# FFN PSUM bank pairing, start-up ordering of the norm and lambda work, and full-height low-part score matmuls in the two-layer trunk kernel

A Trainium2 kernel in Tile, reviewed for correctness before it was run.

## The reference

~~~python
import math
import jax
import jax.numpy as jnp
from jax import lax
import numpy as np
D_MODEL = 1024
BATCH = 1
SEQ = 128
DEPTH = 2
DEC_BATCH = 1
DEC_SEQ = 512
PAST_LEN = 128
GRID_W = 64
POOL_WINDOWS = (2, 4, 8, 16)
POOL_GROUPS = 4
POOL_CH = D_MODEL // 16
POOL_WIDTH = POOL_GROUPS * POOL_CH
FNET_HEADS = 4
FNET_CH = D_MODEL // 16
FNET_WIDTH = FNET_HEADS * FNET_CH
ATTN_HEADS = 4
QK_DIM = D_MODEL // 16
V_DIM = 2 * QK_DIM
Q_WIDTH = ATTN_HEADS * 2 * QK_DIM
ATTN_WIDTH = ATTN_HEADS * V_DIM
IN_WIDTH = POOL_WIDTH + FNET_WIDTH + 2 * Q_WIDTH + ATTN_WIDTH
MIX_WIDTH = POOL_WIDTH + FNET_WIDTH + ATTN_WIDTH
IN_SPLITS = (POOL_WIDTH, POOL_WIDTH + FNET_WIDTH, POOL_WIDTH + FNET_WIDTH + Q_WIDTH, POOL_WIDTH + FNET_WIDTH + 2 * Q_WIDTH)
D_FF = 2816
N_MOD = 9
ROPE_BASE = 10000.0
ROPE_AXIS_DIM = QK_DIM // 2
Q_BLOCK = 128
ATTN_SCALE = QK_DIM ** -0.5
EPS = 1e-6
kernel_name = 'hybrid_pool_fourier_diffattn_prefix_step'
def rmsnorm(x, g):
    xf = x.astype(jnp.float32)
    y = xf * lax.rsqrt(jnp.mean(xf * xf, axis=-1, keepdims=True) + EPS)
    return (y * g.astype(jnp.float32)).astype(x.dtype)
def adaln_params(cond, ada_w, ada_b):
    m = jax.nn.silu(cond) @ ada_w + ada_b
    return m.reshape(cond.shape[:-1] + (N_MOD, D_MODEL))
def mod_norm(x, g, mod, s):
    return rmsnorm(x, g) * (1 + mod[..., 3 * s + 1, :]) + mod[..., 3 * s, :]
def swiglu(h, wi, wo):
    a, b = jnp.split(h @ wi, 2, axis=-1)
    return (jax.nn.silu(a) * b) @ wo
def multiscale_pool(p, pool_w, pool_scale):
    B, L, _ = p.shape
    pf = p.reshape(B, L, POOL_GROUPS, POOL_CH).astype(jnp.float32)
    cs = jnp.concatenate([jnp.zeros_like(pf[:, :1]), jnp.cumsum(pf, axis=1)], axis=1)
    t = np.arange(L)
    outs = []
    for g, w in enumerate(POOL_WINDOWS):
        lo = np.clip(t - w // 2, 0, L)
        hi = np.clip(t + w // 2, 0, L)
        cnt = (hi - lo).astype(np.float32)
        mean = (cs[:, hi, g] - cs[:, lo, g]) / cnt[None, :, None]
        outs.append(mean - pf[:, :, g])
    d = jnp.stack(outs, axis=2).astype(p.dtype)
    y = jnp.einsum('blgc,gcd->blgd', d, pool_w).reshape(B, L, POOL_WIDTH)
    return y * pool_scale
def fourier_mix(f, fnet_w):
    B, L, _ = f.shape
    fg = f.reshape(B, L, FNET_HEADS, FNET_CH).astype(jnp.float32)
    z = jnp.fft.fft2(fg, axes=(1, 3), norm='ortho').real.astype(f.dtype)
    return jnp.einsum('blgc,gcd->blgd', z, fnet_w).reshape(B, L, FNET_WIDTH)
def axial_rope_tables(L):
    rows = L // GRID_W
    row = jnp.repeat(jnp.arange(rows, dtype=jnp.float32), GRID_W)
    col = jnp.tile(jnp.arange(GRID_W, dtype=jnp.float32), rows)
    inv = 1.0 / (ROPE_BASE ** (jnp.arange(0, ROPE_AXIS_DIM, 2, dtype=jnp.float32) / ROPE_AXIS_DIM))
    ang_r = row[:, None] * inv[None, :]
    ang_c = col[:, None] * inv[None, :]
    return (jnp.cos(ang_r), jnp.sin(ang_r), jnp.cos(ang_c), jnp.sin(ang_c))
def _rotate(x, cos, sin):
    cos = cos[:, None, None, :]
    sin = sin[:, None, None, :]
    x1, x2 = jnp.split(x, 2, axis=-1)
    return jnp.concatenate([x1 * cos - x2 * sin, x2 * cos + x1 * sin], axis=-1)
def apply_axial_rope(x, tables):
    cos_r, sin_r, cos_c, sin_c = tables
    xf = x.astype(jnp.float32)
    xr = _rotate(xf[..., :ROPE_AXIS_DIM], cos_r, sin_r)
    xc = _rotate(xf[..., ROPE_AXIS_DIM:], cos_c, sin_c)
    return jnp.concatenate([xr, xc], axis=-1).astype(x.dtype)
def diff_attention(q, k, v, lam):
    B, Lq = q.shape[0], q.shape[1]
    nb = Lq // Q_BLOCK
    qb = jnp.moveaxis(q.reshape((B, nb, Q_BLOCK) + q.shape[2:]), 1, 0)
    def one_block(qblk):
        s = jnp.einsum('bqhcd,bkhcd->bchqk', qblk, k, preferred_element_type=jnp.float32) * ATTN_SCALE
        p = jax.nn.softmax(s, axis=-1)
        w = p[:, 0] - lam * p[:, 1]
        return jnp.einsum('bhqk,bkhd->bqhd', w.astype(v.dtype), v)
    o = lax.map(one_block, qb)
    return jnp.moveaxis(o, 0, 1).reshape((B, Lq) + v.shape[2:])
def token_mix(h, ctx_k, ctx_v, lam, lam_init, w_in, w_out, q_norm_g, k_norm_g, attn_out_g, pool_w, pool_scale, fnet_w):
    B, L, _ = h.shape
    u = h @ w_in
    p, f, q, k, v = jnp.split(u, IN_SPLITS, axis=-1)
    q = rmsnorm(q.reshape(B, L, ATTN_HEADS, 2, QK_DIM), q_norm_g)
    k = rmsnorm(k.reshape(B, L, ATTN_HEADS, 2, QK_DIM), k_norm_g)
    v = v.reshape(B, L, ATTN_HEADS, V_DIM)
    if ctx_k is None:
        o = diff_attention(q, k, v, lam)
    else:
        tables = axial_rope_tables(L)
        q = apply_axial_rope(q, tables)
        k = apply_axial_rope(k, tables)
        ck = ctx_k.reshape(ctx_k.shape[:3] + (2, QK_DIM)).astype(k.dtype)
        k_all = jnp.concatenate([ck, k], axis=1)
        v_all = jnp.concatenate([ctx_v.astype(v.dtype), v], axis=1)
        o = diff_attention(q, k_all, v_all, lam)
    o = rmsnorm(o, attn_out_g) * (1.0 - lam_init)
    mixed = jnp.concatenate([multiscale_pool(p, pool_w, pool_scale), fourier_mix(f, fnet_w), o.reshape(B, L, ATTN_WIDTH)], axis=-1)
    return mixed @ w_out, k.reshape(B, L, ATTN_HEADS, 2 * QK_DIM), v
def trunk_layer(x, mod, ctx_k, ctx_v, lam, lam_init, norm_g, ffn1_wi, ffn1_wo, ffn2_wi, ffn2_wo, w_in, w_out, q_norm_g, k_norm_g, attn_out_g, pool_w, pool_scale, fnet_w):
    h = mod_norm(x, norm_g[0], mod, 0)
    x = x + 0.5 * mod[..., 2, :] * swiglu(h, ffn1_wi, ffn1_wo)
    h = mod_norm(x, norm_g[1], mod, 1)
    y, k, v = token_mix(h, ctx_k, ctx_v, lam, lam_init, w_in, w_out, q_norm_g, k_norm_g, attn_out_g, pool_w, pool_scale, fnet_w)
    x = x + mod[..., 5, :] * y
    h = mod_norm(x, norm_g[2], mod, 2)
    x = x + 0.5 * mod[..., 8, :] * swiglu(h, ffn2_wi, ffn2_wo)
    return x, k, v
def setup_inputs(seed: int = 0) -> dict:
    key = jax.random.key(seed)
    ks = jax.random.split(key, 25)
    def nrm(i, shape, s):
        return jax.random.normal(ks[i], shape, jnp.float32) * s
    return {
        'x_prompt': nrm(0, (BATCH, SEQ, D_MODEL), 1.0),
        'x_sample': nrm(1, (DEC_BATCH, DEC_SEQ, D_MODEL), 1.0),
        'cache_k': nrm(2, (DEC_BATCH, DEPTH, PAST_LEN, ATTN_HEADS, 2 * QK_DIM), 1.0),
        'cache_v': nrm(3, (DEC_BATCH, DEPTH, PAST_LEN, ATTN_HEADS, V_DIM), 1.0),
        'c': nrm(4, (DEC_BATCH, D_MODEL), 1.0),
        'c_ctx': nrm(5, (D_MODEL,), 1.0),
        'norm_g': 1.0 + nrm(6, (DEPTH, 3, D_MODEL), 0.1),
        'ada_w': nrm(7, (DEPTH, D_MODEL, N_MOD * D_MODEL), 0.5 * D_MODEL ** -0.5),
        'ada_b': nrm(8, (DEPTH, N_MOD * D_MODEL), 0.02),
        'ffn1_wi': nrm(9, (DEPTH, D_MODEL, 2 * D_FF), D_MODEL ** -0.5),
        'ffn1_wo': nrm(10, (DEPTH, D_FF, D_MODEL), D_FF ** -0.5),
        'ffn2_wi': nrm(11, (DEPTH, D_MODEL, 2 * D_FF), D_MODEL ** -0.5),
        'ffn2_wo': nrm(12, (DEPTH, D_FF, D_MODEL), D_FF ** -0.5),
        'w_in': nrm(13, (DEPTH, D_MODEL, IN_WIDTH), D_MODEL ** -0.5),
        'w_out': nrm(14, (DEPTH, MIX_WIDTH, D_MODEL), MIX_WIDTH ** -0.5),
        'q_norm_g': 1.0 + nrm(15, (DEPTH, QK_DIM), 0.1),
        'k_norm_g': 1.0 + nrm(16, (DEPTH, QK_DIM), 0.1),
        'lam_q1': nrm(17, (DEPTH, QK_DIM), 0.1),
        'lam_k1': nrm(18, (DEPTH, QK_DIM), 0.1),
        'lam_q2': nrm(19, (DEPTH, QK_DIM), 0.1),
        'lam_k2': nrm(20, (DEPTH, QK_DIM), 0.1),
        'attn_out_g': 1.0 + nrm(21, (DEPTH, V_DIM), 0.1),
        'pool_w': nrm(22, (DEPTH, POOL_GROUPS, POOL_CH, POOL_CH), POOL_CH ** -0.5),
        'pool_scale': 1.0 + nrm(23, (DEPTH, POOL_WIDTH), 0.1),
        'fnet_w': nrm(24, (DEPTH, FNET_HEADS, FNET_CH, FNET_CH), FNET_CH ** -0.5),
    }
def reference(x_prompt, x_sample, cache_k, cache_v, c, c_ctx, norm_g, ada_w, ada_b, ffn1_wi, ffn1_wo, ffn2_wi, ffn2_wo, w_in, w_out, q_norm_g, k_norm_g, lam_q1, lam_k1, lam_q2, lam_k2, attn_out_g, pool_w, pool_scale, fnet_w):
    xp = x_prompt
    xs = x_sample
    ks_new = []
    vs_new = []
    for l in range(DEPTH):
        lam_init = 0.8 - 0.6 * math.exp(-0.3 * l)
        lam = (jnp.exp(jnp.sum(lam_q1[l].astype(jnp.float32) * lam_k1[l].astype(jnp.float32)))
               - jnp.exp(jnp.sum(lam_q2[l].astype(jnp.float32) * lam_k2[l].astype(jnp.float32))) + lam_init)
        lw = (norm_g[l], ffn1_wi[l], ffn1_wo[l], ffn2_wi[l], ffn2_wo[l], w_in[l], w_out[l],
              q_norm_g[l], k_norm_g[l], attn_out_g[l], pool_w[l], pool_scale[l], fnet_w[l])
        mod_ctx = adaln_params(c_ctx, ada_w[l], ada_b[l])
        mod_lat = adaln_params(c, ada_w[l], ada_b[l])[:, None]
        xp, k_l, v_l = trunk_layer(xp, mod_ctx, None, None, lam, lam_init, *lw)
        ks_new.append(k_l)
        vs_new.append(v_l)
        xs, _, _ = trunk_layer(xs, mod_lat, cache_k[:, l], cache_v[:, l], lam, lam_init, *lw)
    new_cache_k = jnp.stack(ks_new, axis=1)
    new_cache_v = jnp.stack(vs_new, axis=1)
    return (xp, xs, new_cache_k, new_cache_v)
_drawn_inputs = setup_inputs
def setup_inputs(seed=0):
    import zlib
    import numpy as np
    out = dict(_drawn_inputs(seed))
    spreads = {}
    factors = {'q_norm_g': 5.733,
     'lam_q1': 8.0,
     'lam_k1': 7.757,
     'lam_q2': 2.868,
     'lam_k2': 8.0,
     'attn_out_g': 2.683,
     'pool_scale': 2.994}
    for name, (base, spread) in spreads.items():
        noise = np.random.default_rng([zlib.crc32(name.encode()), seed]).standard_normal(out[name].shape)
        drawn = base * np.exp(spread * noise) if base else spread * noise
        out[name] = jnp.asarray(drawn.astype(out[name].dtype))
    for name, factor in factors.items():
        out[name] = (out[name] * factor).astype(out[name].dtype)
    return out
~~~

## The kernel before

This version passed the check below.

Parts that the change does not touch are left out, as marked.

~~~python
import math
from collections import deque
import numpy as np
import concourse.bass as bass
import concourse.tile as tile
from concourse import mybir
from concourse.masks import make_identity
F32 = mybir.dt.float32
F32R = mybir.dt.float32r
I32 = mybir.dt.int32
AF = mybir.ActivationFunctionType
ALU = mybir.AluOpType
AX = mybir.AxisListType
D = 1024
L = 2
NLAT = 512
NCTX = 128
NT = NLAT + NCTX
DFF = 2816
NFF = DFF // 128
KD = D // 128
EPS = 1e-6
FFG = (4, 2, 4, 4, 4, 4)
FIRST = 4
SLOT = 2048
NSLOT = 8
USE = {
# ... lines 28 to 31 left out
PADW = 672
ADA_AT = (1, 5)
ON_POOL = (
# ... lines 35 to 37 left out
NORM_KS = ((), (), (), ((0, 1), ()), ((2, 3), ()), ((4, 5), ()), ((6, 7), ()), ((), (0, 1)))
# ... lines 39 to 44 left out
MIX, FFN = Geo(256, 128), Geo(320, 80)
CH = (slice(0, 64), slice(64, 128))
QV, VV, INV = 0, 1280, 2816
FFU = 2 * NFF + sum(g * KD // 8 for g in FFG)
MXU = 12 + 4 + 2 + 6
LAYER_U = 2 * FFU + MXU
class Conv:
    def __init__(self, key, units, src, prep=None, frees=(), n=512, early=False):
        self.key, self.units, self.src, self.prep, self.frees, self.n = key, units, src, prep, frees, n
        self.early, self.at = early, None
class Kernel:
    def __init__(self, tc, A):
        self.tc, self.nc, self.A = tc, tc.nc, A
    def slot(self, shape, dtype, name):
        i = self.freeslots.popleft()
        t = self.pool.tile(shape, dtype, name=name, tag=f"s{i}")
# ... lines 61 to 63 left out
    def big(self, b):
        t = [self.pool.tile([128, n, NT], F32R, name="av", tag=f"big{b}{n}") for n in (6, 2)]
        return lambda i: t[i // 6][:, i % 6, :]
    def psum(self, name="ps"):
        return self.pp.tile([128, 2, 512], F32, name=name, tag="ps")
# ... lines 69 to 153 left out
    def w_dma(self):
        while self.loads and self.rawfree and self.loads[0] not in self.raws:
            u, i = self.loads.popleft(), self.rawfree.popleft()
            if i < 5:
                tag = f"raw{i}" if i < 3 else f"ada{4 - i}"
                raw = self.rawp.tile([128, 1024], F32, name="raw", tag=tag, bufs=1)[:]
# ... lines 160 to 164 left out
            self.raws[u] = (i, raw, self.now)
    def w_split(self, force=False):
        nc = self.nc
        if not self.convs:
# ... lines 169 to 201 left out
        if rec[1] == 2:
            rec[3] = True
            self.open = None
        self.w_prep(c)
        src = c.src([self.raws[u][1] for u in c.units])
        nc.scalar.activation(hi, src, AF.Copy)
        nc.gpsimd.tensor_tensor(lo, src, hi.bitcast(F32), op=ALU.subtract)
        for u in c.frees:
            i = self.raws.pop(u)[0]
            if i in self.rawon:
                self.rawfree.append(i)
# ... lines 213 to 217 left out
        if self.convs and self.convs[0].early and not self.hold:
            if all(u in self.raws and self.raws[u][2] + 2 <= self.now for u in self.convs[0].units):
                self.w_prep(self.convs[0])
        return True
    def w_prep(self, c):
        if c.prep:
# ... lines 224 to 229 left out
    def more_raws(self, ids):
# ... lines 231 to 233 left out
        if 5 in ids:
            self.sc_lent = True
            self.scraw = self.pool.tile([128, 2, 1024], F32, name="scraw", tag="sc")
        for i in ids:
# ... lines 238 to 254 left out
    def w_get(self):
        if not self.wready:
            assert self.w_split(True)
        return self.wready.popleft()
    def w_done(self, rec):
# ... lines 260 to 265 left out
    def block(self, key):
        while key not in self.ready:
            assert self.w_split(True), (key, self.convs[0].key)
        return self.ready[key]
    def block_free(self, key):
        self.w_done(self.ready.pop(key)[0])
    def ada_load(self):
        while self.ada_todo and self.ada_free and not self.ada_stop:
# ... lines 274 to 276 left out
            if buf == "sc":
                t = self.pool.tile([128, 2, 1024], F32, name="ada", tag="sc")
                self.nc.sync.dma_start(out=t[:], in_=src.rearrange("n p k -> p n k"))
                w = [t[:, i, :] for i in range(2)]
            else:
                w = []
                for i, (pool, tag) in enumerate(((self.rawp, "ada0"), (self.pool, "big12"))):
                    t = pool.tile([128, 1024], F32, name="ada", tag=tag, bufs=1)
# ... lines 285 to 287 left out
    def ada_burst(self, pairs):
# ... lines 289 to 300 left out
        row = self.sp.tile([128, 128], F32, name="arow", tag="arow", bufs=1)
# ... lines 302 to 337 left out
    def ada_tick(self):
        self.ada_rest()
        if self.sc_lent and not any(i in self.rawon or self.raw_busy(i) for i in (5, 6)):
            self.sc_lent = False
            self.ada_free.append("sc")
        if self.ada_two and "two" not in self.ada_free and not any(r[3] == "two" for r in self.ada_raw):
# ... lines 344 to 357 left out
    def mm3(self, out, w, x, start, stop):
        mm = self.nc.tensor.matmul
        mm(out, w[0], x[0], start=start, stop=False)
        mm(out, w[0], x[1], start=False, stop=False)
        mm(out, w[1], x[0], start=False, stop=stop)
    def rsqrt(self, v, y, a):
        nc = self.nc
# ... lines 365 to 372 left out
    def rsqrt_pool(self, v, y, a):
        nc = self.nc
        nc.gpsimd.tensor_scalar(
            out=y.bitcast(I32), in0=v.bitcast(I32), scalar1=-0.5, scalar2=float(0x5F3759DF),
            op0=ALU.mult, op1=ALU.add,
        )
        for _ in range(3):
            nc.gpsimd.tensor_tensor(a, y, y, op=ALU.mult)
            nc.gpsimd.tensor_tensor(a, a, v, op=ALU.mult)
            nc.gpsimd.tensor_scalar(out=a, in0=a, scalar1=-0.5, scalar2=1.5, op0=ALU.mult, op1=ALU.add)
            nc.gpsimd.tensor_tensor(y, a, y, op=ALU.mult)
    def split_store(self, hi, lo, src, scale=None):
        nc = self.nc
        if scale is None:
            nc.scalar.activation(hi, src, AF.Copy)
            nc.vector.tensor_tensor(lo, src, hi.bitcast(F32), op=ALU.subtract)
        else:
            nc.scalar.activation(hi, src, AF.Identity, scale=scale)
            nc.vector.scalar_tensor_tensor(
                out=lo, in0=src, scalar=scale, in1=hi.bitcast(F32), op0=ALU.mult, op1=ALU.subtract
            )
    def ntile(self, name, n):
# ... lines 395 to 397 left out
    def sq_acc(self, g, d, eng=None):
# ... lines 399 to 404 left out
        else:
            sq = self.ntile("sq", self.geo.n[g])
            nc.scalar.activation(sq, xd, AF.Square)
            eng = eng or (nc.vector if self.geo is FFN and g == 0 and d > 4 else nc.gpsimd)
            eng.tensor_tensor(self.acc[g], sq, self.acc[g], op=ALU.add)
    def norm_ss(self, g):
# ... lines 411 to 414 left out
        for c in range(n):
            nc.tensor.matmul(
                ps[:m, 0, c : c + 1], self.acc[g][:, c * m : c * m + m], self.ones, start=True, stop=True,
            )
        v, y, a = (self.sp.tile([128, 4], F32, name=nm, tag=nm)[:m, :n] for nm in ("nv", "ny", "na"))
# ... lines 420 to 425 left out
    def norm_bc(self, g):
# ... lines 427 to 429 left out
        for c in range(w // m):
            nc.tensor.matmul(
                ps[:, 0, c * m : c * m + m], self.rtok[g][:, c : c + 1].to_broadcast([m, 128]),
                self.ident[:m, :m], start=True, stop=True,
            )
        y = self.ntile("y", w)
# ... lines 436 to 452 left out
    def new_h(self):
        self.h = [
            [self.pool.tile([128, 4, NT], F32R, name=f"h{i}{j}", tag=f"H{2 * i + j}") for j in range(2)]
# ... lines 456 to 459 left out
    def norm_lo(self, l, s, g, k, t, pieces):
        o = self.geo.half[g][0]
        for c0, c1, cond in pieces:
            hi, lo = (self.hk(i, k)[:, c0:c1] for i in range(2))
            self.nc.vector.scalar_tensor_tensor(
                out=lo, in0=t[:, c0 - o : c1 - o], scalar=self.mod(l, 3 * s, k, cond),
                in1=hi.bitcast(F32), op0=ALU.add, op1=ALU.subtract,
            )
    def norm_ks(self, l, s, g, ks, piece=0):
# ... lines 469 to 477 left out
    def hf_tile(self, g):
        if g:
            t = self.pool.tile([128, 3, 1280], F32, name="hf", tag="big16")
            self.hf[1] = [t[:, i, :] for i in range(2)]
            self.x4 = t[:, 2, :]
        else:
            self.hf[0] = [
                self.pool.tile([128, 1280], F32, name="hf", tag=f"big{i}2")[:] for i in range(2)
# ... lines 486 to 491 left out
    def xop(self, name, tag):
        t = self.pool.tile([128, 2, 1280], F32R, name=name, tag=tag)
# ... lines 494 to 496 left out
    def x_lo(self, name, src):
        hi, lo = self.X[name]
        self.nc.vector.tensor_tensor(lo, src, hi.bitcast(F32), op=ALU.subtract)
    def hf_second(self, l, s, step):
        nc = self.nc
        if step == 0:
            self.norm_ss(1)
        elif step == 1:
            self.norm_bc(1)
# ... lines 506 to 554 left out
    def down(self, l, s, pieces, nxt, get, free, ahead, rest=None):
# ... lines 556 to 559 left out
        for g in (1, 0):
            pss = {}
            for d, ks in self.late(n, ahead) if g else [(d, range(n)) for d in range(KD)]:
# ... lines 563 to 583 left out
                if g == 0:
                    if nxt is not None and nxt[1] == 1:
                        if d == 1:
                            self.ada_second(False)
                            while self.ada_raw or self.ada_todo:
                                self.now += 2
# ... lines 590 to 594 left out
                            self.new_h()
                            self.norm_ss(1)
                        elif d == 2:
                            self.norm_bc(1)
# ... lines 599 to 629 left out
    def prod(self, key, x, out, start):
        mm = self.nc.tensor.matmul
        _, w0, w1 = self.block(key)
        x0, x1 = self.X[x]
        for i, (w, v) in enumerate(((w0, x0), (w1, x0), (w0, x1))):
            for k in range(4):
                mm(
                    out, w[:, k * 128 : k * 128 + 128], v[:, k * 320 : k * 320 + 320],
                    start=start and i == k == 0, stop=i == 2 and k == 3, skip_group_check=not start,
                )
        self.block_free(key)
    def ffn(self, l, s, gate, nxt):
# ... lines 642 to 646 left out
        half = [slice(*self.geo.half[g]) for g in range(2)]
        tt, add, sub, mul = nc.vector.tensor_tensor, ALU.add, ALU.subtract, ALU.mult
        def av(n):
            aps = []
            for tag, m in [(f"s{vslots[0]}", 3), (f"s{vslots[1]}", 3), ("big02", 2), ("big12", 2)]:
                if len(aps) < 2 * n:
                    t = self.pool.tile([128, m, NT], F32R, name="av", tag=tag)
# ... lines 654 to 656 left out
        def end(n=2):
            for _ in range(min(n, len(ends))):
                ends.pop(0)()
        def gated(p, g):
            h = half[g]
            tt(p["b"][:, h], p["a"][:, h], p["b"][:, h] if g == 0 or p["early"] else p["D"], op=mul)
        def finish(p, pair):
# ... lines 664 to 668 left out
            ends.append(lambda: tt(lo, b, hi.bitcast(F32), op=sub))
        def banks(p, names):
            t = self.psum()
            for i, n in enumerate(names):
                p[n] = t[:, i, :320]
        def step(p, name, now=None, pump=99):
# ... lines 675 to 692 left out
            else:
                if name == "A11":
                    nc.scalar.activation(p["a"][:, half[0]], bank, AF.Silu)
                tt(p["b"][:, half[0]], bank, p["b"][:, half[0]], op=sub if p["neg"] else add)
                p["neg"] = False
            if now is not None:
                now()
# ... lines 700 to 704 left out
        def new(j):
            a, b = (self.tp.tile([128, PADW], F32, name=n, tag="t" + n)[:, :NT] for n in "ab")
            return {"j": j, "neg": True, "early": j < FIRST, "a": a, "b": b}
        def first():
            self.hold = True
            ps = [new(0), new(1)] + [{"j": j, "neg": True, "early": True} for j in (2, 3)]
            for p, ab in zip(ps[2:], (("y", "t"), ("acc", "sq"))):
                p["a"], p["b"] = (self.nb[n][:, :NT] for n in ab)
            def st(name, j, now=None, pump=0):
                if name == "S2":
                    banks(ps[j], "DC")
                elif name in ("S1", "S6"):
                    banks(ps[j], "A" if name == "S1" else "E")
                step(ps[j], name, now, pump)
            def last(name, j):
                st(name, j, lambda: finish(ps[j], pairs[j]))
            for j in range(2):
                st("S2", j)
                if self.hooks:
                    self.hooks.pop(0)()
                    self.pump(n=2)
            b1 = self.hf[1]
            tt(self.x4, b1[1], b1[0], op=sub)
            self.x_hi("X4", self.x4)
            if self.rtok[0] is None:
                self.norm_ss(0)
            self.prep((f, "S5", 2))
            self.prep((f, "S5", 3))
            self.x_lo("X4", self.x4)
            self.pump(n=4)
            st("S2", 2)
            self.norm_bc(0)
            self.hf_tile(0)
            b2 = self.hf[0]
            self.hf_ks(l, s, 0, range(4, 8))
            self.xop("B22", "H1")
            self.x_hi("B22", b2[1])
            self.prep((f, "S1", 0))
            st("A22", 0)
            st("S2", 3)
            self.hf_ks(l, s, 0, range(4))
            for j in range(1, FIRST):
                st("A22", j)
            self.x_lo("B22", b2[1])
            self.wcap = 6
            assert self.wslots <= 6
            vslots.extend(self.freeslots.popleft() for _ in range(2))
            x1, x3 = (
                self.pool.tile([128, 1280], F32, name="x13", tag=f"s{vslots[i]}")[:] for i in range(2)
            )
            P = self.pool.tile([128, 3, 1280], F32R, name="P", tag="big06")
            self.X["X3"] = (P[:, 0, :], P[:, 1, :])
            self.xop("X1", "H0")
            self.pump(n=2)
            tt(x3, b2[0], b2[1], op=sub)
            self.x_hi("X3", x3)
            tt(x1, b1[0], b2[1], op=add)
            (nc.gpsimd if "X7" in ON_POOL[f != (0, 0)] else nc.vector).tensor_tensor(b2[1], b1[1], b2[1], op=add)
            self.x_hi("X1", x1)
            self.x_lo("X3", x3)
            st("S5", 0)
            self.x_lo("X1", x1)
            (nc.gpsimd if "X6" in ON_POOL[f != (0, 0)] else nc.vector).tensor_tensor(b2[0], b1[0], b2[0], op=add)
            self.prep((f, "S1", 1))
            st("S5", 1)
            Q = self.pool.tile([128, 3, 1280], F32R, name="Q", tag="big16")
# ... lines 771 to 779 left out
            self.x_hi("X6", b2[0])
            self.ada_second(True)
            pairs = av(FFG[0])
            if l == s == 0:
# ... lines 784 to 810 left out
            self.pump()
            st("S7", 3)
            if l == s == 0:
                self.ada_tick()
            end()
            last("S6", 3)
            self.pump()
            end()
            self.hold = False
            self.pump()
            if self.ada_todo or s == 0:
                self.less_raws((4, 5, 6))
                self.ada_stop = False
            return pairs
        j0 = 0
        for gi, gn in enumerate(FFG):
            pairs = first() if gi == 0 else None
            for j in range(FIRST if gi == 0 else j0, j0 + gn):
                p = new(j)
                if s and j == NFF - 2:
                    self.ada_stop = True
                banks(p, "DC")
                banks(p, "AE")
                step(p, "S2")
                end(1)
                step(p, "S5")
                end()
                step(p, "A22")
                self.ada_tick()
                step(p, "A11")
                step(p, "S1")
                if l == s == 0:
                    self.ada_tick()
                step(p, "S6")
                if pairs is None:
                    pairs = av(gn)
                step(p, "S7", lambda: finish(p, pairs[j - j0]))
            end()
            pieces = [self.cut(p) for p in pairs]
            n = len(pieces)
            per = 4 // n
            def get(d):
                _, hi, lo = self.block((f, "D", (gi, d // per)))
                o = d % per * n * 128
# ... lines 855 to 860 left out
            else:
                if s == 0:
                    self.less_raws((3,))
                else:
                    self.ada_second(False)
                    while self.ada_raw:
                        self.now += 4
# ... lines 868 to 875 left out
    def mix_consts(self, l):
        nc, A = self.nc, self.A
        t = self.pool.tile([128, 2048], F32, name="mixc", tag="sc")
# ... lines 879 to 884 left out
        for i in (1, 0):
            nc.sync.dma_start(out=self.rope[i], in_=A["cs"])
            for j in range(2):
                g = self.gqk[:, 2 * i + j, :].unsqueeze(1).to_broadcast([128, 4, 64])
                nc.gpsimd.tensor_tensor(self.rope[i][:, j], self.rope[i][:, j], g, op=ALU.mult)
        nc.sync.dma_start(out=self.fblk, in_=A["fblk"][l].rearrange("t p n -> p t n"))
        self.c64 = self.tp.tile([128, PADW], F32, name="c64", tag="tb")[:, :256].rearrange("p (t n) -> p t n", t=2)
# ... lines 892 to 894 left out
    def fourier_consts(self, cw):
# ... lines 896 to 898 left out
        for ct in range(2):
            for j in range(2):
                nc.tensor.matmul(
                    ps[:, ct, j * 128 : (j + 1) * 128], self.c64[:, j, :], self.fblk[:, ct, :],
                    start=True, stop=True,
                )
        nc.scalar.copy(self.cw, ps[:, :, :256])
    def pool_windows(self, pp, inv):
        nc = self.nc
        steps = []
        def add(out, a, b, op):
            steps.append(lambda: nc.gpsimd.tensor_tensor(out(), a(), b(), op=op))
        for i in range(2):
            p = pp[i]
            bufs = {}
            def buf(n, bufs=bufs):
                if n not in bufs:
                    bufs[n] = self.tp.tile([128, PADW], F32, name="win", tag="tb")
                return bufs[n]
            src = lambda i=i: pp[i]
            lo, hi = 0, PADW
# ... lines 920 to 933 left out
            add(
                lambda p=p: p[:, 8:664], lambda buf=buf: buf(1)[:, 8:664], lambda p=p: p[:, 8:664],
                ALU.subtract,
            )
        return steps
# ... lines 939 to 959 left out
    def qk_scale(self, i, hp, ts, ahead=2):
# ... lines 961 to 963 left out
        c = 1.0 / 64 if i else 1.0
        (nc.vector if ahead == 1 else nc.gpsimd).tensor_scalar(
            out=v, in0=v, scalar1=c, scalar2=64 * c * EPS, op0=ALU.mult, op1=ALU.add
        )
        a = self.sp.tile([128, 5, 4], F32, name="sa", tag="sqa", bufs=1)[:, n, :]
# ... lines 969 to 971 left out
        r = self.sp.tile([128, 5, 4], F32, name="sr", tag="sqr", bufs=1)[:, n, :]
# ... lines 973 to 982 left out
        self.defer.append((self.tick + 2, scale))
    def flush(self, ps, every=False):
        nc = self.nc
        self.tick += 1
# ... lines 987 to 1002 left out
    def k_store(self, todo, ps):
        nc = self.nc
        ops = [
            (c, dst, ps[CH[c], j, hs])
            for j, (hp, t, _) in enumerate(todo) for c in range(2) for hs, dst in self.kdst(hp, c, t + 1)
        ]
        for c, dst, src in ops:
            nc.scalar.activation(dst[CH[c]], src, AF.Copy)
        for c, dst, src in ops:
            nc.vector.tensor_tensor(dst[CH[1 - c]], src, dst[CH[c]].bitcast(F32), op=ALU.subtract)
    def kdst(self, hp, c, j):
        both = slice(0, 2)
# ... lines 1015 to 1029 left out
    def seg_tile(self, ps, w, t):
        mm = self.nc.tensor.matmul
        self.now += 2
        for k in range(KD):
            wk = w[k // 4][:, :, k % 4, :]
            h0, h1 = (self.hk(i, k)[:, t * 128 : t * 128 + 128] for i in range(2))
            mm(ps[:, 0, :256], h0, wk[:, 0, :], start=(k == 0), stop=False)
            mm(ps[:, 0, :256], h1, wk[:, 0, :], start=False, stop=False)
            mm(ps[:, 0, :256], h0, wk[:, 1, :], start=False, stop=(k == KD - 1))
    def table(self, func):
        self.nc.scalar.activation(self.junk, self.ones, func)
# ... lines 1041 to 1061 left out
    def kqv_start(self, l, hp):
        nc, A = self.nc, self.A
        t = self.pool.tile([128, 6 * NT], F32, name="kqv", tag=f"big{hp}6")
        self.kqv.append(t)
        cols = slice(hp * 256, hp * 256 + 256)
        nc.sync.dma_start(out=self.vt(hp, 0), in_=A["cv"][l][:, cols])
        ck = self.tp.tile([128, PADW], F32, name="ck", tag="ta")[:, :256]
        nc.sync.dma_start(out=ck, in_=A["ck"][l][:, cols])
        nc.sync.dma_start(out=t[:, INV : INV + PADW], in_=A["inv"][hp])
        return ck
    def q_T(self, ps, hp, t, h):
        q = self.kqv[hp][:, QV + t * 256 + h * 128 : QV + t * 256 + h * 128 + 128]
        self.nc.tensor.transpose(ps[:, 0, 384:512], q, self.ident[:])
        self.qps = ps[:, 0, 384:512]
    def q_hi(self):
        for c in range(2):
            for o in (CH[c], CH[1 - c]):
                self.nc.scalar.activation(self.qs[o, c, :], self.qps[CH[c]], AF.Copy)
    def q_lo(self):
        for c in range(2):
            r = CH[c]
            self.nc.vector.tensor_tensor(
                self.qs[r, 2, :], self.qps[r], self.qs[r, c, :].bitcast(F32), op=ALU.subtract
            )
    def scores(self, n, hp, t, h):
        nc = self.nc
        mm = nc.tensor.matmul
        nk = 640 if t < 4 else 128
        wid = nk // 2 if t < 4 else 128
        ss = []
        for c in range(2):
            ps = self.psum("sc")
            k = self.keys(hp, c, h, t)
            r = CH[c]
            for g in range(nk // wid):
                kg = k[:, g * wid : (g + 1) * wid]
                mm(ps[:, g, :wid], self.qs[:, c, :], kg, start=True, stop=False)
                mm(ps[:, g, :wid], self.qs[r, 2, :], kg[r], start=False, stop=True)
            ss.append(ps[:, : nk // wid, :wid])
        self.ssps = ps
        if self.fin and self.fin[0][0] < n - 2:
            self.out_T(ps)
        return ss
    def softmax(self, n, hp, t, h, ss, sums):
        nc = self.nc
        nk = 640 if t < 4 else 128
        wid = nk // 2 if t < 4 else 128
        hh = 2 * hp + h
        mx = self.sp.tile([128, 2], F32, name="mx", tag="mx")
        nb = self.sp.tile([128, 2], F32, name="nb", tag="nb")
        rq = self.rq[:, t, 2 * hh : 2 * hh + 2]
        P = [self.att[2 * (n % 2) + c][:, :nk] for c in range(2)]
        for c in range(2):
            k = slice(c, c + 1)
            nc.vector.tensor_reduce(mx[:, k], ss[c], axis=AX.XY, op=ALU.max)
            nc.vector.scalar_tensor_tensor(
                out=nb[:, k], in0=mx[:, k], scalar=-1.0, in1=rq[:, k], op0=ALU.mult, op1=ALU.mult
            )
            nc.scalar.activation(
                P[c].rearrange("p (g n) -> p g n", n=wid), ss[c], AF.Exp, bias=nb[:, k],
                scale=rq[:, k], accum_out=sums[:, k],
            )
        return P
    def difference(self, P, sums):
        nc = self.nc
        rec = self.sp.tile([128, 1], F32, name="rec", tag="rec")
        nc.vector.reciprocal(rec[:], sums[:, 1:2])
        nr = self.sp.tile([128, 1], F32, name="nr", tag="nr")
# ... lines 1130 to 1152 left out
    def values(self, n, hp, t, h, ps):
# ... lines 1154 to 1162 left out
        if h == 0:
            self.oS = self.ntile("acc", 256)
            self.oss = self.sp.tile([128, 4], F32, name="oss", tag="ss")[:, :2]
# ... lines 1166 to 1168 left out
    def out_norm(self, n, hp, t, s0):
        nc = self.nc
        f3 = lambda ap: ap.rearrange("p (h d) -> p h d", d=128)
        e, v, a, r = (self.sp.tile([128, 4], F32, name=nm, tag=nm)[:, :2] for nm in ("oe", "ov", "oa", "or"))
        nc.gpsimd.tensor_tensor(e, s0, s0, op=ALU.mult)
        nc.gpsimd.tensor_scalar(out=e, in0=e, scalar1=128 * EPS, scalar2=None, op0=ALU.mult)
        nc.gpsimd.tensor_tensor(v, self.oss, e, op=ALU.add)
        nc.gpsimd.tensor_scalar(out=v, in0=v, scalar1=1.0 / 128, scalar2=None, op0=ALU.mult)
        self.rsqrt_pool(v, r, a)
        on = self.ntile("y", 256)
        nc.gpsimd.tensor_tensor(f3(on), f3(self.oS), r.unsqueeze(2).to_broadcast([128, 2, 128]), op=ALU.mult)
        self.fin.append((n, hp, t, on))
    def out_T(self, ps):
# ... lines 1182 to 1185 left out
    def out_store(self):
        while self.outs:
            ps, hp, t = self.outs.popleft()
            if hp == 1 and len(self.mixa) == 1:
                m = self.pool.tile([128, 4, NT], F32R, name="mixa1", tag="H0")
# ... lines 1191 to 1193 left out
    def mixing(self, l, nxt):
# ... lines 1195 to 1199 left out
        self.kb = [self.pool.tile([128, 2 * NT], F32R, name="kb", tag=f"big{c}2") for c in range(2)]
        self.kx = [
            self.rawp.tile([128, 1024], F32R, name="kx", tag=f"ada{i}", bufs=1) for i in range(2)
        ]
        cks = self.cks
        self.ssq = [self.sp.tile([128, 5, 4], F32, name=f"ssq{i}", tag=f"ssq{i}", bufs=1) for i in range(2)]
# ... lines 1206 to 1211 left out
        self.qk_scale(1, 0, (4,))
        self.norm_ss(0)
        self.qk_tile(k[1], 2, 1, 0)
        self.pump()
# ... lines 1216 to 1294 left out
        def p_unit(i, g):
            if g == 1:
                p = self.tp.tile([128, PADW], F32, name="pp", tag="ta")
                nc.gpsimd.memset(p[:, 0:8], 0.0)
                nc.gpsimd.memset(p[:, 520:536], 0.0)
                nc.gpsimd.memset(p[:, 664:672], 0.0)
                st.setdefault("pp", []).append(p)
            else:
# ... lines 1303 to 1314 left out
            if i == 1:
                self.small.extend(self.pool_windows(st["pp"], [t[:, INV : INV + PADW] for t in self.kqv]))
                st["ct"] = []
                for j in range(2):
                    t = self.pool.tile([128, 2560], F32, name=f"dft{j}", tag=f"H{1 + j}")
# ... lines 1320 to 1323 left out
        def g_unit(t0):
# ... lines 1325 to 1328 left out
            for t in ts:
                for c in range(2):
                    f = st["fT"][:, c, NLAT:] if t == 4 else st["fT"][:, c, t // 2 + t % 2 * 256 :][:, :255:2]
                    nc.tensor.matmul(
                        ps[:, t - t0, c * 256 : c * 256 + 256], f, self.cw[:, c, :], start=True, stop=True
                    )
            if t0 < 4:
# ... lines 1336 to 1343 left out
        def y_unit(c):
# ... lines 1345 to 1361 left out
            nc.vector.tensor_tensor(y[:, :256], ps[:, 0, :256], y[:, 256:512], op=ALU.add)
            nc.vector.tensor_tensor(y[:, 256:512], ps[:, 0, :256], y[:, 256:512], op=ALU.subtract)
            self.split_store(*pair(2 + c), y)
            self.unslot(slot)
# ... lines 1366 to 1368 left out
        def pool_unit():
            while self.small:
                self.small.popleft()()
            for i in range(2):
                ps = self.psum("py")
                pp = st["pp"][i]
                nc.tensor.matmul(ps[:, 0, :], self.pblk[:, i, :], pp[:, 8:520], start=True, stop=True)
                nc.tensor.matmul(ps[:, 1, :128], self.pblk[:, i, :], pp[:, 536:664], start=True, stop=True)
                hi, lo = pair(i)
                flat = ps[:].rearrange("p a b -> p (a b)")[:, :NT]
# ... lines 1379 to 1403 left out
        for n in range(len(steps) + 1):
            if n < len(steps):
                hp, t, h = steps[n]
                if h == 0:
                    state[hp, t] = self.sp.tile([128, 4], F32, name="sums", tag="sums")
# ... lines 1409 to 1442 left out
        pieces = [self.cut(pair(m)) for m in (2, 3, 0, 1)] + heads(1)
        its, done = [], []
        def get(d):
            while 8 * len(its) < 6 * d + 6:
                its.append(self.w_get())
            def w(k):
                u, c = divmod(6 * d + k, 8)
                return tuple(its[u][1][:, i, c * 128 : c * 128 + 128] for i in range(2))
            return w
        def free(d):
            while 8 * len(done) + 8 <= 6 * d + 6:
                done.append(self.w_free(its[len(done)]))
        self.more_raws((3, 4, 5, 6))
        self.down(l, 5, pieces, nxt, get, free, 0, rest)
    def consts(self):
        nc, A, cp = self.nc, self.A, self.cp
        scT = self.sp.tile([128, KD, 2], F32, name="scT", tag="scT", bufs=1)
        nc.sync.dma_start(out=scT[:], in_=A["ccT"])
        self.scP = cp.tile([128, KD, 32], F32, name="scP")
        nc.gpsimd.memset(self.scP[:], 0.0)
        nc.scalar.activation(self.scP[:, :, :2], scT[:], AF.Silu)
        self.qs = cp.tile([128, 3, 128], F32R, name="qs")
        self.ones = cp.tile([128, 2], F32, name="ones")
        nc.gpsimd.memset(self.ones[:], 1.0)
        self.ones, self.junk = self.ones[:, :1], self.ones[:, 1:]
        self.ident = cp.tile([128, 128], F32, name="ident")
        make_identity(nc, self.ident)
        self.modv, self.adab, self.ng, self.psc = [], [], [], []
        for l in range(L):
            for lst, src, nm, shape in (
                (self.modv, None, "modv", [128, 72, 2]),
                (self.adab, "adab", "adab", [128, 72]), (self.ng, "ng", "ng", [128, 3, KD]),
                (self.psc, "psc", "psc", [128, 2]),
            ):
                t = cp.tile(shape, F32, name=f"{nm}{l}")
                if src:
                    nc.scalar.dma_start(out=t[:], in_=A[src][l])
                lst.append(t)
    def consts2(self):
        nc, A, cp = self.nc, self.A, self.cp
        self.rq = cp.tile([128, 5, 8], F32, name="rq")
        gao = cp.tile([128, L], F32, name="gao")
        self.gao = [gao[:, l : l + 1] for l in range(L)]
        nc.sync.dma_start(out=gao[:], in_=A["gao"])
        self.lam = self.pool.tile([128, L, 4, 64], F32, name="lam", tag="big06")
        nc.sync.dma_start(out=self.lam[:], in_=A["lam"].partition_broadcast(128))
        self.lsum = cp.tile([128, L, 2], F32, name="lsum")
        self.nlams = cp.tile([128, L], F32, name="nlam")
    def lam_dots(self):
        nc = self.nc
        pr = self.cp.tile([128, 64], F32, name="pr")
        for l in range(L):
            for j in range(2):
                nc.vector.scalar_tensor_tensor(
                    out=pr[:], in0=self.lam[:, l, 2 * j, :], scalar=1.0, in1=self.lam[:, l, 2 * j + 1, :],
                    op0=ALU.mult, op1=ALU.mult, accum_out=self.lsum[:, l, j : j + 1],
                )
    def lam_exp(self, l):
        nc = self.nc
        init = 0.8 - 0.6 * math.exp(-0.3 * l)
        nc.scalar.activation(self.lsum[:, l, :], self.lsum[:, l, :], AF.Exp)
        nc.vector.scalar_tensor_tensor(
            out=self.nlams[:, l : l + 1], in0=self.lsum[:, l, 1:2], scalar=-init, in1=self.lsum[:, l, 0:1],
            op0=ALU.add, op1=ALU.subtract,
        )
        nc.vector.tensor_scalar(
            out=self.gao[l], in0=self.gao[l], scalar1=1.0 - init, scalar2=None, op0=ALU.mult
        )
    def start(self):
        nc, A = self.nc, self.A
        self.x = self.pool.tile([128, KD, NT], F32, name="x", tag="x")
        ada = {}
        def ada_in(n):
            i, t = self.slot([128, 2, 1024], F32, "ada")
            nc.sync.dma_start(out=t[:], in_=A["adat"][0, n : n + 2].rearrange("n p k -> p n k"))
            ada[n] = i, [t[:, j, :] for j in range(2)]
# ... lines 1519 to 1523 left out
        def burst(d):
            ns = (8 + d, d)
            self.ada_burst([(0, n, ada[n][1]) for n in ns])
            for n in ns:
                self.unslot(ada.pop(n)[0])
        x_in(0)
        x_in(1)
# ... lines 1531 to 1538 left out
        self.w_dma()
        self.consts2()
        self.ada_load()
        self.geo = FFN
        for d in range(KD):
            for g in (1, 0):
                self.sq_acc(g, d, nc.vector)
        burst(0)
        self.ada_rest()
        self.norm_ss(1)
        burst(2)
        self.ada_rest()
        self.hf_second(0, 0, 1)
        self.wcap = 8
        self.now += 2
        self.pump(n=1)
        self.hf_second(0, 0, 2)
        self.hf_second(0, 0, 3)
        self.now += 2
        self.pump(n=3)
        self.x_lo("B11", self.hf[1][0])
        def more(d):
            burst(d)
            self.ada_rest()
            self.hf_ks(0, 0, 1, (d, d + 1))
        self.hooks = [lambda d=d: more(d) for d in (4, 6)]
        self.lam_dots()
    def run(self):
        nc, A, tc = self.nc, self.A, self.tc
        self.stream()
        self.wcap = 8
        self.freeslots = deque(range(NSLOT))
        self.acc, self.rstd, self.rtok = [None, None], [None, None], [None, None]
        self.ada_todo = deque((0, 8 * s + d) for s in (2, 4, 3, 5, 7, 6, 8) for d in range(0, 8, 2))
        self.ada_raw, self.ada_half = deque(), None
        self.modset, self.acc_live = set(), 0
        self.ada_stop = self.sc_lent = self.ada_two = False
        self.ada_free, self.hooks = deque(["sc"]), []
        with (
            tc.tile_pool(name="cp", bufs=1) as self.cp,
            tc.tile_pool(name="pool", bufs=1) as self.pool,
            tc.tile_pool(name="rawp", bufs=1) as self.rawp,
            tc.tile_pool(name="tp", bufs=2) as self.tp,
            tc.tile_pool(name="sp", bufs=4) as self.sp,
            tc.tile_pool(name="pp", bufs=4, space=bass.MemoryType.PSUM) as self.pp,
            tc.manual_schedule(),
        ):
            self.nb = {n: self.cp.tile([128, 768], F32, name=n) for n in ("acc", "sq", "t", "y")}
# ... lines 1587 to 1597 left out
def pack(inp):
# ... lines 1599 to 1608 left out
    m["gao"] = a["attn_out_g"].T
    m["lam"] = np.stack([a["lam_q1"], a["lam_k1"], a["lam_q2"], a["lam_k2"]], 1)
    m["ck"] = a["cache_k"][0].reshape(L, 128, 512)
    m["cv"] = a["cache_v"][0].reshape(L, 128, 512)
# ... lines 1613 to 1662 left out
    colp = np.tile(np.arange(64, dtype=f), rows)
# ... lines 1664 to 1689 left out
_OUTS = {"yt": (D, NT), "nk": (L, NCTX, 512), "nv": (L, NCTX, 512)}
def kernel(**inputs):
    import concourse.bacc as bacc
    from concourse.bass_utils import run_bass_kernel_spmd
    arrays = pack(inputs)
    nc = bacc.Bacc("TRN2", target_bir_lowering=False, num_devices=1, dynamic_dma_scratch_size=1024)
    A = {}
    for name, v in arrays.items():
        A[name] = nc.dram_tensor(f"in_{name}", v.shape, F32, kind="ExternalInput").ap()
    for name, shape in _OUTS.items():
        A[name] = nc.dram_tensor(f"out_{name}", shape, F32, kind="ExternalOutput").ap()
# ... lines 1701 to 1711 left out
~~~

## The change

The change shortens the critical path in three places. The FFN pairs its four product banks by lifetime, so the tile holding C and E is released earlier than the one holding D and A. The start-up phase computes the first token half's norm statistics early and defers the lambda dot products to a third hook inside the first FFN. The attention scores keep the low part of q in one zero-padded plane per component, so both matmuls of a score group run over all 128 partitions. The dot products' scratch moves into the `arow` slot, which helps pay for the wider `qs`.

~~~diff
--- before.py
+++ after.py
@@ -745,8 +745,10 @@
             self.hf_ks(l, s, 0, range(4))
             for j in range(1, FIRST):
                 st("A22", j)
             self.x_lo("B22", b2[1])
+            if self.hooks:
+                self.hooks.pop(0)()
             self.wcap = 6
             assert self.wslots <= 6
             vslots.extend(self.freeslots.popleft() for _ in range(2))
             x1, x3 = (
@@ -828,10 +830,10 @@
             for j in range(FIRST if gi == 0 else j0, j0 + gn):
                 p = new(j)
                 if s and j == NFF - 2:
                     self.ada_stop = True
-                banks(p, "DC")
-                banks(p, "AE")
+                banks(p, "CE")
+                banks(p, "DA")
                 step(p, "S2")
                 end(1)
                 step(p, "S5")
                 end()
@@ -1080,9 +1082,9 @@
     def q_lo(self):
         for c in range(2):
             r = CH[c]
             self.nc.vector.tensor_tensor(
-                self.qs[r, 2, :], self.qps[r], self.qs[r, c, :].bitcast(F32), op=ALU.subtract
+                self.qs[r, 2 + c, :], self.qps[r], self.qs[r, c, :].bitcast(F32), op=ALU.subtract
             )
     def scores(self, n, hp, t, h):
         nc = self.nc
         mm = nc.tensor.matmul
@@ -1091,13 +1093,12 @@
         ss = []
         for c in range(2):
             ps = self.psum("sc")
             k = self.keys(hp, c, h, t)
-            r = CH[c]
             for g in range(nk // wid):
                 kg = k[:, g * wid : (g + 1) * wid]
                 mm(ps[:, g, :wid], self.qs[:, c, :], kg, start=True, stop=False)
-                mm(ps[:, g, :wid], self.qs[r, 2, :], kg[r], start=False, stop=True)
+                mm(ps[:, g, :wid], self.qs[:, 2 + c, :], kg, start=False, stop=True)
             ss.append(ps[:, : nk // wid, :wid])
         self.ssps = ps
         if self.fin and self.fin[0][0] < n - 2:
             self.out_T(ps)
@@ -1460,9 +1461,10 @@
         nc.sync.dma_start(out=scT[:], in_=A["ccT"])
         self.scP = cp.tile([128, KD, 32], F32, name="scP")
         nc.gpsimd.memset(self.scP[:], 0.0)
         nc.scalar.activation(self.scP[:, :, :2], scT[:], AF.Silu)
-        self.qs = cp.tile([128, 3, 128], F32R, name="qs")
+        self.qs = cp.tile([128, 4, 128], F32R, name="qs")
+        nc.gpsimd.memset(self.qs[:, 2:, :].bitcast(F32), 0.0)
         self.ones = cp.tile([128, 2], F32, name="ones")
         nc.gpsimd.memset(self.ones[:], 1.0)
         self.ones, self.junk = self.ones[:, :1], self.ones[:, 1:]
         self.ident = cp.tile([128, 128], F32, name="ident")
@@ -1489,13 +1491,13 @@
         self.lsum = cp.tile([128, L, 2], F32, name="lsum")
         self.nlams = cp.tile([128, L], F32, name="nlam")
     def lam_dots(self):
         nc = self.nc
-        pr = self.cp.tile([128, 64], F32, name="pr")
+        pr = self.sp.tile([128, 128], F32, name="pr", tag="arow", bufs=1)[:, :64]
         for l in range(L):
             for j in range(2):
                 nc.vector.scalar_tensor_tensor(
-                    out=pr[:], in0=self.lam[:, l, 2 * j, :], scalar=1.0, in1=self.lam[:, l, 2 * j + 1, :],
+                    out=pr, in0=self.lam[:, l, 2 * j, :], scalar=1.0, in1=self.lam[:, l, 2 * j + 1, :],
                     op0=ALU.mult, op1=ALU.mult, accum_out=self.lsum[:, l, j : j + 1],
                 )
     def lam_exp(self, l):
         nc = self.nc
@@ -1556,14 +1558,14 @@
         self.hf_second(0, 0, 3)
         self.now += 2
         self.pump(n=3)
         self.x_lo("B11", self.hf[1][0])
+        self.norm_ss(0)
         def more(d):
             burst(d)
             self.ada_rest()
             self.hf_ks(0, 0, 1, (d, d + 1))
-        self.hooks = [lambda d=d: more(d) for d in (4, 6)]
-        self.lam_dots()
+        self.hooks = [lambda d=d: more(d) for d in (4, 6)] + [self.lam_dots]
     def run(self):
         nc, A, tc = self.nc, self.A, self.tc
         self.stream()
         self.wcap = 8
~~~

## The check

The check is the build for the chip, then a run in the instruction-level simulator with its race detector on. The run must end, and the outputs must be finite and agree with the reference within bounds. The ways it can end:

A. it passes
B. a data race: two accesses to the same memory (SBUF, PSUM or DRAM) that nothing orders, a PSUM bank conflict among them
C. a semaphore race: a wait that different increments can meet, or an increment or clear that is not ordered with a wait and can change what the wait sees
D. deadlock or hang: instructions wait on each other for ever, whether the build finds the cycle, the simulator stops, or the run times out
E. NaN or inf turns up in an output or on the way
F. wrong values: finite, but they differ from the reference by more than the check allows
G. a read of memory that was never written or still holds another tile's data, or an access out of bounds
H. the build refuses the kernel: no space, an operand or instruction that the hardware rules do not allow, or a check of the builder such as low-precision accumulation
I. the chip stops the program with an error

## The review, before the run

**Score matmuls.** `q_hi` copies q of component c into both halves of `qs[:, c, :]`. `k_store` puts the high part of k in `CH[c]` and the low part in `CH[1 - c]`. The old second product was `qs[r, 2, :]` with `kg[r]`, which is q-low times k-high over 64 rows. The new one uses `qs[:, 2 + c, :]` with all of `kg`. Rows `CH[c]` hold q-low and the other 64 rows hold zero, so the extra terms are 0 times a finite k-low. The sum is unchanged.

- Every byte read is written. The memset covers `qs[:, 2:, :]`, and `q_lo` rewrites only `qs[r, 2 + c, :]`, so the zero halves survive every step.
- All 128 rows of `kg` were already read by the first matmul.
- `start=True` then `stop=True` on one region is unchanged. `qs` is one persistent Tile tensor, so Tile tracks the next `q_lo` against earlier matmul reads.

**Memset dtype.** `memset(self.qs[:, 2:, :].bitcast(F32), 0.0)` is the only visible place where an F32R matmul operand is written through an F32 view. Zero has the same bits either way, so values are safe. A builder rule on how F32R operands are produced could object. No supplied rule says so, and this is the least trusted line.

**Bank pairing.** `banks` stores `t[:, i, :320]` under each name, and `first()` already allocates A and E separately, so no adjacency is assumed. Each name still owns a full 512-word bank. The Trainium skill's PSUM page says a starting matmul clears written-bits over its own 2 KiB bank only, so no accumulation group can disturb its neighbour.

The Strassen operands suggest D takes S2 and A22, C takes S5 and A11, A takes S1 and S7, and E takes S6. DA then lives from S2 to `finish`, and CE from S5 to S6. Slots are given at first write, so calling `banks(p, "CE")` first is harmless. Even if all of the previous trip's tiles were still held at S5, the count is 2 + 2 = 4, and `pp` has `bufs=4`. `ada_tick` runs after `end()`, when only two are held.

**Hooks.** The loop over `range(2)` pops `more(4)` and `more(6)`. The new pop after `x_lo("B22")` runs `lam_dots`. Later FFNs see an empty list. `self.lam` sits in `big06`, and its next visible user is `P`, allocated after the pop. `hf_tile` uses `big16`, `big02` and `big12`.

**`arow` reuse.** It has one buffer, so a pending adaLN row would block `pr`. `more` ends each burst with `ada_rest()`, and no visible burst falls between `more(6)` and `lam_dots`. `pr` is only scratch; the result goes to `lsum`. `lam_exp` must come after the hook. Its call site is not shown, but Exp belongs with the attention phase.

**Early `norm_ss(0)`.** Both halves of `acc` are complete after the `sq_acc` loop. The guard `if self.rtok[0] is None` skips the second call, and `norm_bc(0)` is unmoved. `nv`, `ny` and `na` have four buffers. `nb["acc"]` becomes pair 3's scratch only later. In `first()` this removes one PSUM request while DC tiles are held.

**Space.** `qs` grows by 512 B per partition and `pr` returns 256 B, so the net is +256 B. The visible pools add up as follows:

- `pool` 176128
- `rawp` 20480
- `tp` 10752
- `cp` about 17.9 KB before the change
- `sp` about 2.6 KB

That is about 227.9 KB before and 228.1 KB after. The Trainium skill's SBUF page gives 229376 B active; less the 1024 B scratch requested here, 228352 remain. It fits by roughly 200 B on this count, though omitted tiles could use that up. Reusing `arow` fits an author who had counted the bytes.

**Numerics.** The products and the split scheme are unchanged.

Chances: A 0.74, B 0.03, C 0.01, D 0.04, E 0.01, F 0.03, G 0.03, H 0.10, I 0.01.

Forecast: A

## The result

The version passed the check. It also gave the right result on a Trainium2 chip.

## An earlier try

An earlier version of this change gave wrong values:

~~~text
output 0 (1, 128, 1024): relative error 1.533e-06 (under 2e-2 is asked for); farthest at (0, 119, 367): 0.41206061840057373 for 0.41208600997924805
output 1 (1, 512, 1024): relative error 2.811e-02 (under 2e-2 is asked for); farthest at (0, 342, 501): 1.8833341598510742 for 2.704735279083252
output 2 (1, 2, 128, 4, 128): relative error 8.629e-07 (under 2e-2 is asked for); farthest at (0, 1, 25, 2, 69): -0.8087236285209656 for -0.8087171316146851
output 3 (1, 2, 128, 4, 128): relative error 8.678e-07 (under 2e-2 is asked for); farthest at (0, 1, 123, 0, 39): -3.6528470516204834 for -3.652853012084961
~~~

From that version to this one:

~~~diff
--- before.py
+++ after.py
@@ -1486,19 +1486,19 @@
         gao = cp.tile([128, L], F32, name="gao")
         self.gao = [gao[:, l : l + 1] for l in range(L)]
         nc.sync.dma_start(out=gao[:], in_=A["gao"])
         self.lam = self.pool.tile([128, L, 4, 64], F32, name="lam", tag="big06")
         nc.sync.dma_start(out=self.lam[:], in_=A["lam"].partition_broadcast(128))
         self.lsum = cp.tile([128, L, 2], F32, name="lsum")
         self.nlams = cp.tile([128, L], F32, name="nlam")
     def lam_dots(self):
         nc = self.nc
-        pr = self.ntile("t", 64)
+        pr = self.sp.tile([128, 128], F32, name="pr", tag="arow", bufs=1)[:, :64]
         for l in range(L):
             for j in range(2):
                 nc.vector.scalar_tensor_tensor(
                     out=pr, in0=self.lam[:, l, 2 * j, :], scalar=1.0, in1=self.lam[:, l, 2 * j + 1, :],
                     op0=ALU.mult, op1=ALU.mult, accum_out=self.lsum[:, l, j : j + 1],
                 )
     def lam_exp(self, l):
         nc = self.nc
         init = 0.8 - 0.6 * math.exp(-0.3 * l)
~~~

## Which parts matter

Each of these was run through the same check:

- the change without its part at lines 1095 to 1099 (from `r = CH[c]`) of the kernel before: passed the check
- the change without its part at lines 1464 to 1464 (from `self.qs = cp.tile([128, 3, 128], F32R, name="qs")`) of the kernel before: was refused by the build ("IndexError: index 3 for dimension 1 is out of range [0, 3) for [128, 3, 128]. Note bass does not support negative indexing. /   line 1703, in kernel: Kernel(tc, A).run() /   line 1593, in run: self.mixing(l, (l, 2))")
- the change without its part at lines 1493 to 1497 (from `pr = self.cp.tile([128, 64], F32, name="pr")`) of the kernel before: was refused by the build ("ValueError: Not enough space for pool "sp" with 2.5625 kb per partition, max_allocated=0 in MemoryType.SB. There was 2.375 kb per partition left /   Pool allocated at kernel.py:1584 /   line 1704, in kernel: Kernel(tc, A).run()")

## Why

**Scratch of the lambda dot products.** The earlier try decides this one. It differed only in `pr = self.ntile("t", 64)`. `first()` gives pair 2 its buffers from `(("y", "t"), ("acc", "sq"))`, so pair 2's `b` is `self.nb["t"]`.

The new hook runs after `st("S2", 2)` and after the loop that calls `st("A22", j)` up to j = 3. Pair 2 is therefore part-way through, and `finish` comes later. `ntile`'s body is left out, but if it returns a slice of `nb`, four products were written over columns 0 to 63 of a live buffer. Tile orders such writes, so no race appears.

The errors fit. Lambda is shared by both trunks, yet outputs 0, 2 and 3 agreed to about 1e-6, so `lsum` was right. Only output 1, the 512 latent tokens, was wrong, at 2.811e-02. The kernel treats columns from `NLAT` as the prompt, so columns 0 to 63 are latents. Why the farthest token is 342 is not settled, because the early steps and the packing are left out.

In this version `pr` is a fresh tile on `arow` with `bufs=1`. Tile orders it against the adaLN row, and each `more` ends its burst with `ada_rest()`. Under the old order `lam_dots` ran at the end of `start()`, before any pair existed.

**Lifetime of `lam`.** It sits in `big06`. The pop stands above `P = self.pool.tile(..., tag="big06")`, so in code order the dots read `lam` before that slot is asked for again. A pop below the first write of `P` would have `P` asking for the slot while `lam` still had a reader (not run).

**Space.** With `pr` left in `cp`, the build refused pool `sp`: 2.5625 kb asked for, 2.375 kb left, so 192 B short. Taking `pr` out returns 64 × 4 = 256 B. If nothing is lost to padding, the accepted version has 64 B per partition to spare.

**Planes of `qs`.** Without the fourth plane the build stopped with `index 3 for dimension 1 is out of range`. In `scores`, rows `CH[c]` of plane 2 + c hold q-low and the other rows hold zero from `nc.gpsimd.memset(self.qs[:, 2:, :].bitcast(F32), 0.0)`. The added 64 rows contribute zero times a finite k-low. The build accepted the F32 view of the F32R tile. Without the memset those rows would never have been written, and the simulator fills such memory with NaN (not run).

**The check does not resolve the low part.** With the old `scores` body kept, component 1 reads `self.qs[r, 2, :]` on rows 64 to 127. The new `q_lo` puts component 1 in plane 3, so those rows are zero and its q-low term is dropped. That version still passed. The pass therefore shows finite operands and sound high-part products; the exactness of q-low rests on reading the code.

**Bank pairing and early norm.** Each name still has its own 512-word bank through `p[n] = t[:, i, :320]`. The Trainium skill's PSUM page confines a starting matmul's clearing to its own bank. `pp` has four buffers, and a deadlock over slots would have stopped the build. `self.norm_ss(0)` runs after the `sq_acc` loop of `start()`, and `if self.rtok[0] is None` skips the second call. No run isolates these two parts.

The exact lifetimes of the four banks are not settled, because much of the body of `step` is left out.

## On a chip

This version also gave the right result on a Trainium2 chip, so the outputs are not left open. Nothing shown tells whether it became faster there, nor how far the q-low term is exact on the chip.

## The review in hindsight

The forecast was right. Three steps carried it: placing the hook above `P`, arguing that `arow` has no row pending after `ada_rest()`, and the zero-half argument for the wider score matmul.

The byte count reached the right side with a margin that was too wide. It said "It fits by roughly 200 B on this count". The refused build gives 192 B short with `pr` in `cp`, hence about 64 B to spare once its 256 B are returned. The review did say that left-out tiles could use up its margin.

The least trusted line, the memset through an F32 view, was accepted by the build. "`pr` is only scratch" was sound here because `arow` was free. The review tested the new home against the adaLN row but did not say that the other scratch, `self.nb`, was already lent to pairs 2 and 3 at that point, which, if `ntile` returns a slice of it, is what undid the earlier try.

## What to carry to other kernels

When work is moved later in a kernel, list which scratch buffers are on loan at the new place. Under Tile a named buffer reused in place gets ordered writes, so an overwrite raises no race and can show up as wrong values alone. When one tile grows, count the bytes of every pool that follows, since a later pool may be the one refused. A loose tolerance can pass a kernel that drops a correction term, so check low-part products by reading which rows and planes are written.
